# A change to a kernel

A Trainium2 kernel in raw Bass. Each change is traced through the code before it is run; then its result is given, and at the end why.

## The inputs

From the reference program:

~~~python
D_MODEL = 1024
BATCH = 1
SEQ = 256
DEPTH = 1
CTX_LEN = 256
GRID_W = 64
D_MIX = D_MODEL
HEAD_DIM = 64
D_POOL = D_MIX // 4
D_RWKV = (D_MIX - D_POOL) // 2
D_HGRN = D_MIX - D_POOL - D_RWKV
POOL_WINDOWS = (2, 4, 8, 16)
N_POOL_GROUPS = len(POOL_WINDOWS)
POOL_GROUP = D_POOL // N_POOL_GROUPS
H_RWKV = D_RWKV // HEAD_DIM
H_HGRN = D_HGRN // HEAD_DIM
LORA_W = 64
LORA_A = 64
N_DIR = 2
HGRN_CHUNK = 32
D_RWKV_IN = 3 * D_RWKV + N_DIR * (LORA_W + LORA_A)
D_IN = D_POOL + D_RWKV_IN + 2 * D_HGRN + N_DIR * D_HGRN + D_MIX
ALPHA = float((2 * DEPTH) ** 0.25)
BETA = float((8 * DEPTH) ** -0.25)
LN_EPS = 1e-5
GN_EPS = 64e-5
RMS_EPS = 1e-6
DEPTH_2 = 2
SB_HEADS = 8
FOX_HEADS = 8
DSA_HEADS = 8
DSA_KV_HEADS = 2
DSA_GROUP = DSA_HEADS // DSA_KV_HEADS
IDX_HEADS = 4
IDX_DIM = 64
BRANCH_WIDTH = SB_HEADS * HEAD_DIM
N_BRANCH = 3
D_FF = 4 * D_MODEL
ROPE_THETA = 500000.0
ROT_DIM = HEAD_DIM // 4
Q_BLOCK = 128
TOPK_MAX = 256
NORM_EPS = 1e-6
COL_TOTAL = sum(COL_SIZES)
def setup_inputs(seed=0):
    out = dict(first_inputs(seed))
    for name, value in second_inputs(seed + 1).items():
        if name != "x":
            out[name + "_2"] = value
    return out
def setup_inputs(seed=0):
    import zlib
    import numpy as np
    out = dict(_drawn_inputs(seed))
    spreads = {}
    factors = {'rwkv_a0': 4.52,
     'rwkv_gn_g': 3.821,
     'rwkv_gn_b': 5.895,
     'hgrn_norm_g': 3.7,
     'g_final_2': 7.443,
     'pool_scale': 3.165}
    for name, (base, spread) in spreads.items():
        noise = np.random.default_rng([zlib.crc32(name.encode()), seed]).standard_normal(out[name].shape)
        drawn = base * np.exp(spread * noise) if base else spread * noise
        out[name] = jnp.asarray(drawn.astype(out[name].dtype))
    for name, factor in factors.items():
        out[name] = (out[name] * factor).astype(out[name].dtype)
    return out
~~~

## The kernel

This version passes the check below. Parts that the changes do not touch are left out, as marked.

~~~python
import collections
from contextlib import ExitStack
import numpy as np
import concourse.bass as bass
from concourse import mybir
F32 = mybir.dt.float32
I32 = mybir.dt.int32
ALU = mybir.AluOpType
ACT = mybir.ActivationFunctionType
AX = mybir.AxisListType.X
P = 128
D = 1024
KT = D // P
T = 256
HALF = 64
MODC = 3 * D
N_RW = 384
JT = N_RW // P
# ... lines 19 to 29 left out
SLOTS = 3
NB = 8
CONST = {}
FIRST_CONST = 3 * P
def constants():
# ... lines 35 to 53 left out
    for g, win in enumerate((2, 4, 8, 16)):
        left, right = win // 2, win - 1 - win // 2
        row, x = np.arange(P) // 64, np.arange(P) % 64
        lo, hi = np.maximum(x - left, 0), np.minimum(x + right, 63)
# ... lines 58 to 75 left out
STACK_A = [("mod_b", 24), ("rwkv_w0", 6), ("rwkv_a0", 6), ("rwkv_k_k", 3), ("rwkv_k_a", 3), ("rwkv_r_k", 6),
           ("rwkv_gn_g", 3), ("rwkv_gn_b", 3), ("hgrn_lb_logits", 6), ("hgrn_norm_g", 3), ("pool_scale", 2),
           ("ln_g", 8), ("ln_b", 8), ("rwkv_shift", 33)]
STACK_B = [("g_mix_2", 16), ("g_mlp_2", 16), ("g_final_2", 8)]
ROWS_A = sum(n for _, n in STACK_A)
ROWS_B = sum(n for _, n in STACK_B)
COL = {}
for _n, (_name, _rows) in enumerate(STACK_A + STACK_B):
# ... lines 84 to 93 stand in the diff
            [(0, 0, 512)], [(0, 512, 512)], [(0, 1024, 512)],
            [(0, 1536, 512)], [(0, 2048, 512)], [(0, 2560, 512)]] + [[(0, 4172 + 512 * n, 512)] for n in range(6)]
N_IN = len(LAYER_IN)
# ... lines 97 to 106 stand in the diff
        self.filled = sem(name + "_filled")
        self.emptied = {"A": sem(name + "_emptied_act"), "D": sem(name + "_emptied_dve")}
        self.at = {g: k for k, (g, _) in enumerate(plan) if g}
        self.n_filled = sum(1 for g, _ in plan if g)
        self.n_emptied = {e: sum(1 for g, x in plan if g and x == e) for e in "AD"}
        assert not loops or len(plan) % banks == 0
    def bank(self, g):
        return self.first + self.at[g] % self.banks
    def _full(self, g):
        return sum(1 for x, _ in self.plan[:self.at[g] + 1] if x)
    def _empty(self, g):
        e = self.plan[self.at[g]][1]
        return e, sum(1 for x, y in self.plan[:self.at[g] + 1] if x and y == e)
    def start(self, eng, which):
        if self.loops:
            sem, n = (self.filled, self.n_filled) if which == "P" else (self.emptied[which], self.n_emptied[which])
            eng.sem_inc(sem, n)
    def wait_filled(self, eng, g, it=0, before=0):
        n = self._full(g) + (0 if before or not self.loops else self.n_filled)
        eng.wait_ge(self.filled, it * self.n_filled + n)
    def wait_emptied(self, eng, g, it=0, before=0):
        e, n = self._empty(g)
        n += 0 if before or not self.loops else self.n_emptied[e]
        eng.wait_ge(self.emptied[e], it * self.n_emptied[e] + n)
    def wait_free(self, pe, g, it=0):
        k, before = self.at[g] - self.banks, 0
        while k < 0 or not self.plan[k][0]:
            if k < 0:
                if not self.loops or before:
                    return
                k, before = k + len(self.plan), 1
            else:
                k -= self.banks
        self.wait_emptied(pe, self.plan[k][0], it, before)
    def wait_all(self, eng):
        for e in "AD":
            if self.n_emptied[e]:
                eng.wait_ge(self.emptied[e], self.n_emptied[e] * (self.loops + 1 if self.loops else 1))
class Pool:
    def __init__(self, sem, name, plan, first, banks):
        self.filled = sem(name + "_filled")
        self.emptied = {"A": sem(name + "_emptied_act"), "D": sem(name + "_emptied_dve")}
        self.first, self.at, self.fill, self.empty, self.before = first, {}, {}, {}, {}
        at, held, met = 0, [None] * banks, {"A": 0, "D": 0}
        for g, e, n in plan:
            at = (at + at % n) % banks
            met[e] += 1
            self.at[g], self.fill[g], self.empty[g] = at, len(self.fill) + 1, (e, met[e])
            self.before[g] = [h for h in held[at:at + n] if h]
            held[at:at + n] = [g] * n
            at = (at + n) % banks
        self.met = met
    def bank(self, g):
        return self.first + self.at[g]
    def wait_filled(self, eng, g):
        eng.wait_ge(self.filled, self.fill[g])
    def wait_emptied(self, eng, g):
        e, n = self.empty[g]
        eng.wait_ge(self.emptied[e], n)
    def wait_free(self, pe, g):
        for e in "AD":
            last = [self.empty[h][1] for h in self.before[g] if self.empty[h][0] == e]
            if last:
                pe.wait_ge(self.emptied[e], max(last))
    def wait_all(self, eng):
# ... lines 172 to 188 stand in the diff
        steps.append((x, met[x] // n, met[x] % n))
# ... lines 190 to 193 left out
def run_streams(**streams):
    for x, _, _ in order_of_streams():
        next(streams[x])
# ... lines 197 to 205 stand in the diff
    "I": [x for l in range(1, 7) for x in ([(f"i{l}{d}", "A", 1) for d in range(2)],
                                           [(f"{y}{l}{d}", "D", 1) for d in range(2) for y in ("xt" if l < 6 else "x")])],
# ... lines 208 to 216 left out
def pool_of(x, j, k):
# ... lines 218 to 221 left out
    return {"T": "tail", "E": "prepare", "Y": "prepare", "N": "hgrn", "Q": "hgrn", "H": "hgrn", "M": "out"}.get(x, "rwkv")
def plan_of(pool):
# ... lines 224 to 233 stand in the diff
def plan_layer():
    p = [("ss1", "A", 1), ("qc0", "A", 1), ("qc1", "A", 1), ("kc", "A", 1), ("qi", "A", 1), ("vc", "A", 1), ("ki", "A", 1), ("wi", "D", 1),
# ... lines 236 to 252 left out
class LayerPool(Pool):
    def wait_filled(self, eng, g, l):
        Pool.wait_filled(self, eng, (g, l))
    def wait_emptied(self, eng, g, l):
        Pool.wait_emptied(self, eng, (g, l))
    def wait_free(self, pe, g, l):
        Pool.wait_free(self, pe, (g, l))
    def bank(self, g, l):
        return Pool.bank(self, (g, l))
# ... lines 262 to 266 left out
def build(nc, a, out, first=True, second=True, dump=None):
    ctx = ExitStack()
    with ctx:
        sems = {}
        def sem(name):
            if name not in sems:
                sems[name] = ctx.enter_context(nc.semaphore(name))
            return sems[name]
        arena = ctx.enter_context(nc.sbuf_tensor("arena", [P, 207 * 256], F32))
        top = [0]
        def take(n, shape=None):
            v = arena[:, top[0]:top[0] + n]
            top[0] += n
            assert top[0] <= 207 * 256, top[0]
            if shape:
                names = "abcd"[:len(shape)]
                v = v.rearrange("p (" + " ".join(names) + ") -> p " + " ".join(names),
                                **{x: s for x, s in zip(names, shape)})
            return v
        psum = ctx.enter_context(nc.psum_tensor("psum", [P, NB, 512], F32))
        ring = take(SLOTS * KT * 512, (SLOTS, KT, 512))
        const = take(N_CONST)
        cols = take(ROWS_A + ROWS_B)
        xr = take(KT * T, (KT, T))
        cos, sin = take(T), take(T)
# ... lines 292 to 298 left out
        def cst(name):
            o, n, of_layers = CONST[name]
            return (const2 if of_layers else const)[:, o:o + n]
# ... lines 302 to 305 left out
        us = take(11 * 512, (11, 512))
# ... lines 307 to 315 left out
        modc = take(48, (24, 2))
        silu_c = take(16, (KT, 2))
# ... lines 318 to 321 left out
        pos_i = take(T).bitcast(I32)
        dmid, nmid, ecol = take(8, (2, 4)), take(8, (2, 4)), take(16, (2, 2, 4))
        share = top[0]
        hq = take(JT * T, (JT, T))
        hi = take(JT * 512, (JT, 512))
        hz = take(6 * 512, (6, 512))
# ... lines 328 to 335 left out
        se = take(2 * T, (2, T))
# ... lines 337 to 346 left out
        cross = iback.rearrange("p (h d t) -> p h d t", h=2, d=2)
# ... lines 348 to 355 stand in the diff
        assert top[0] <= late
# ... lines 357 to 363 stand in the diff
        top[0] = late
        xt = take(KT * 512, (KT, 512))
        pv = take(2 * T, (2, T))
        pooled = take(2 * T, (2, T))
        top[0] = base
        ht = take(KT * T, (KT, T))
        gt = take(24 * T, (24, T))
# ... lines 371 to 400 left out
        assert KT * T + 32 * T <= (2 * KT + 36) * T
# ... lines 402 to 408 stand in the diff
        hg = Pool(sem, "hgrn", plan_of("hgrn"), 6, 2)
        wo = Pool(sem, "mixed_out", [(f"wo{n}", "D", 1) for n in range(4)], 4, 4)
        rd = Banks(sem, "read", PLAN_READ)
        ly = LayerPool(sem, "layer", [((g, l), e, n) for l in range(LAYERS) for g, e, n in plan_layer()], 0, NB)
        en = Banks(sem, "end", PLAN_END)
        s_slot = [sem(f"slot{s}_landed") for s in range(SLOTS)]
        s_used = sem("chunks_used")
        s_const = sem("constants_landed")
        s_tables = sem("tables_landed")
        s_in = sem("inputs_landed")
        s_out = sem("out_landed")
        def bank(b, g, l=None):
            return psum[:, b.bank(g) if l is None else b.bank(g, l), :]
        def two(b, g, n0=0, n1=512, rows=slice(0, P), l=None):
# ... lines 423 to 434 left out
        def ht_flat(k):
            return ht[:, k, :]
# ... lines 437 to 443 stand in the diff
            return dict(xr=xr, ht=ht)
        N_SMALL = len(STACK_A) + len(STACK_B) + 6
        block = ctx.enter_context(nc.Block())
# ... lines 447 to 473 stand in the diff
                else:
                    before, end = divmod(l * LAYER_CHUNKS + i - SLOTS, LAYER_CHUNKS)
                    if CHUNK_ENDS[end]:
                        ly.wait_filled(sp, CHUNK_ENDS[end], before)
                    else:
                        sp.wait_ge(sem("down_read"), 6 * before + (end - 28 - (end > 31)) + 1)
                for dst, src in pieces:
                    sp.dma_start(dst, src).then_inc(s_slot[n % SLOTS], 16)
# ... lines 482 to 562 left out
        def prepare_tensor(pe, j, take_bank, turn):
            for x, w, src in (("w", wup, us[:, 9, :]), ("a", aup, us[:, 10, :])):
                if x == "w" and j == 0:
                    pe.wait_ge(sem("tanh_ready"), 1)
# ... lines 567 to 570 left out
                    yield
# ... lines 572 to 578 stand in the diff
            for d in range(2):
                mm = pe.matmul(b[:, 0:T], cst("blocks"), bt[:, d, :], start=d == 0, stop=d == 1)
# ... lines 581 to 583 left out
        def score_tensor(pe, j, take_bank, turn):
# ... lines 585 to 596 left out
            if j == 0:
                tl.wait_all(pe)
# ... lines 599 to 1014 left out
        def _(pe):
            ident, ones, blocks = cst("ident"), cst("ones"), cst("blocks")
            def used():
                pe.drain().then_inc(s_used, 1)
            def take_bank(b, g, it=None):
                if it is None:
                    b.wait_free(pe, g)
                else:
                    b.wait_free(pe, g, it)
                return bank(b, g, it)
            def turn(dst, src):
                n = src.shape[0]
                return pe.transpose(dst, src, ident[0:n, 0:n])
            def parameter_columns():
                pe.wait_ge(s_in, 16 * N_SMALL)
                for g, st, n in (("colsA", stackA, ROWS_A), ("colsB", stackB, ROWS_B)):
                    turn(take_bank(setup, g)[:, 0:n], st[0:n, :]).then_inc(setup.filled, 1)
            def raw_latent():
                pe.wait_ge(sem("x_landed"), 32)
                for g in range(4):
                    b = take_bank(setup, f"xr{g}")
                    for k in range(2):
                        for m in range(2):
                            o = k * T + m * P
                            mm = turn(b[:, o:o + P], x4[:, 2 + m, (2 * g + k) * P:(2 * g + k + 1) * P])
                    mm.then_inc(setup.filled, 1)
            pe.wait_ge(s_const, 16)
            pe.wait_ge(sem("c_landed"), 32)
# ... lines 1043 to 1088 stand in the diff
                        for t in range(2):
                            for k in range(KT):
# ... lines 1091 to 1097 stand in the diff
                            mm = pe.matmul(b[:, 0:T], xt[:, k, T + m * P:T + (m + 1) * P], w[:, k, 0:T], start=k == 0, stop=k == KT - 1)
# ... lines 1099 to 1110 stand in the diff
                        for gg in range(2):
                            g = 2 * n + gg
                            for m in range(2):
                                mm = pe.matmul(b[gg * HALF:(gg + 1) * HALF, m * P:(m + 1) * P], pv[:, m, g * HALF:(g + 1) * HALF],
# ... lines 1115 to 1122 stand in the diff
                        tl.wait_emptied(pe, f"pool{n}_0")
                        for gg in range(2):
# ... lines 1125 to 1130 stand in the diff
                    yield
                run_streams(T=tail_tensor(), E=turns_of(prepare_tensor, pe, take_bank, turn), S=turns_of(score_tensor, pe, take_bank, turn),
                            L=turns_of(full_tensor, pe, take_bank, turn), I=turns_of(inverse_tensor, pe, take_bank, turn),
                            C=turns_of(chain_tensor, pe, take_bank, turn), Y=turns_of(read_tensor, pe, take_bank, turn),
                            H=turns_of(hgrn_tensor, pe, take_bank, turn), Q=turns_of(hgrn_out_tensor, pe, take_bank, turn),
# ... lines 1136 to 1142 stand in the diff
                                       skip_group_check=True)
# ... lines 1144 to 1158 left out
            else:
                pe.sem_inc(s_used, len(FIRST))
                pe.wait_ge(setup.emptied["D"], 1)
                pe.sem_inc(setup.filled, 4)
# ... lines 1163 to 1260 left out
        def prepare_scalar(act, j, copy, done, emptied):
# ... lines 1262 to 1288 left out
            act.drain()
# ... lines 1290 to 1293 left out
            for d in range(2):
                act.wait_ge(sem("e_cumulated"), 2 * j + d + 1)
                for c in range(4):
                    q = slice(c * P, (c + 1) * P)
                    act.activation(sw[:, d, q], sw[:, d, q], ACT.Exp, scale=-DECAY, bias=dmid[:, d, c:c + 1])
                    if c >= 2:
# ... lines 1300 to 1305 stand in the diff
                done("e_decays")
# ... lines 1307 to 1309 left out
        def score_scalar(act, j, copy, done, emptied):
            if j == 0:
                act.wait_ge(sem("zeroed"), 1)
            def tokens(g, dst):
# ... lines 1314 to 1412 left out
        def _(act):
            def copy(dst, src, scale=1.0):
                return act.activation(dst, src, ACT.Copy, scale=scale)
            def done(name):
                act.drain().then_inc(sem(name), 1)
            def emptied(b, ins):
# ... lines 1419 to 1432 stand in the diff
                done("silu_ready")
# ... lines 1434 to 1489 stand in the diff
                            Y=turns_of(read_scalar, act, copy, done, emptied), H=turns_of(hgrn_scalar, act, copy, done, emptied),
                            Q=turns_of(hgrn_out_scalar, act, copy, done, emptied), N=turns_of(rwkv_out_scalar, act, copy, done, emptied),
                            M=nothing(len(GROUPS["M"])))
                act.activation(rstd_ln[:, 0:1], one_, ACT.Ln)
                for k in range(KT):
                    act.wait_ge(sem("centred"), k + 1)
                    act.activation(sq[:, k, :], xr[:, k, :], ACT.Square).then_inc(sem("ln_squared"), 1)
                rd.wait_filled(act, "lnvar")
                emptied(rd, act.activation(rstd_ln, bank(rd, "lnvar")[:, 0:T], ACT.Ln, bias=eps(LN_EPS), scale=1.0 / D))
                act.drain()
# ... lines 1500 to 1516 left out
        def gained(dve, gain, ready, ks):
            for k in ks:
                dve.tensor_scalar(raw[:, k, :], xr[:, k, :], gain[:, k:k + 1], None, ALU.mult).then_inc(sem(ready), 1)
        def normed(dve, fence, ready):
            dve.reciprocal(rsq, rsq)
# ... lines 1522 to 1535 stand in the diff
            dve.wait_ge(sem("lb_exp"), 1)
# ... lines 1537 to 1541 left out
            fence()
# ... lines 1543 to 1549 stand in the diff
                if t < JT:
# ... lines 1551 to 1560 left out
            for d in range(2):
                o = COL["rwkv_r_k"] + JT * d
                dve.tensor_copy(rc[:, :, 3 + d:4 + d], cols[:, o:o + JT].unsqueeze(2))
            fence()
# ... lines 1565 to 1579 stand in the diff
                        S=turns_of(score_vector, dve, done, emptied, bc, fence), L=turns_of(full_vector, dve, done, emptied, bc, fence),
                        I=turns_of(inverse_vector, dve, done, emptied, bc, fence), C=turns_of(chain_vector, dve, done, emptied, bc, fence),
                        Y=turns_of(read_vector, dve, done, emptied, bc, fence), H=turns_of(hgrn_vector, dve, done, emptied, bc, fence),
# ... lines 1583 to 1585 left out
            for n in range(4):
                wo.wait_filled(dve, f"wo{n}")
                for t in range(2):
                    k = 2 * n + t
                    ins = dve.scalar_tensor_tensor(xr[:, k, :], bank(wo, f"wo{n}")[:, t * T:(t + 1) * T], modc[:, 2 * KT + k, 0:1],
                                                   xr[:, k, :], ALU.mult, ALU.add)
                    ins.then_inc(sem("summed"), 1)
            rd.wait_filled(dve, "lnsum")
            fence()
            for k in range(KT):
                dve.scalar_tensor_tensor(xr[:, k, :], bank(rd, "lnsum")[:, 0:T], -1.0 / D, xr[:, k, :], ALU.mult, ALU.add).then_inc(
                    sem("centred"), 1)
            fence()
            dve.sem_inc(rd.emptied["D"], 1)
            dve.wait_ge(sem("ln_scaled"), 1)
            gain = cols[:, COL["g_mix_2"]:COL["g_mix_2"] + KT]
# ... lines 1602 to 1606 left out
        def prepare_vector(dve, j, done, emptied, bc, fence):
# ... lines 1608 to 1640 left out
            done("e_bonus")
# ... lines 1642 to 1647 stand in the diff
                dve.scalar_tensor_tensor(la[:, d, :], la[:, d, :], -1.0, cl[:, d, :], ALU.mult, ALU.mult)
# ... lines 1649 to 1828 left out
        def layer_vector(dve, l, done, emptied, bc, fence):
# ... lines 1830 to 1926 left out
            for b_ in range(3):
                for n in range(4):
# ... lines 1929 to 1931 left out
                    gate = gt[:, 8 * b_ + 2 * n:8 * b_ + 2 * n + 2, :]
# ... lines 1933 to 1967 left out
        def _(dve):
            def done(name):
                dve.drain().then_inc(sem(name), 1)
            def emptied(b, ins):
                ins.then_inc(b.emptied["D"], 1)
# ... lines 1973 to 1982 left out
            setup.wait_filled(dve, "colsC")
            emptied(setup, dve.tensor_copy(ccol, bank(setup, "colsC")[:, 0:16].rearrange("p (s k) -> p s k", s=2)))
            done("c_columns")
            dve.wait_ge(sem("x_landed"), 32)
# ... lines 1987 to 1993 left out
            for g in range(4):
                setup.wait_filled(dve, f"xr{g}")
                emptied(setup, dve.tensor_copy(xr[:, 2 * g:2 * g + 2, :], bank(setup, f"xr{g}").rearrange("p (a t) -> p a t", a=2)))
            if first:
                dve.wait_ge(sem("std_ready"), 1)
                dve.reciprocal(rstd4, rstd4)
                fence()
# ... lines 2001 to 2029 stand in the diff
            emptied(setup, dve.tensor_copy(cols[:, ROWS_A:], bank(setup, "colsB")[:, 0:ROWS_B]))
# ... lines 2031 to 2033 left out
            else:
                dve.sem_inc(sem("residual_ready"), KT)
# ... lines 2036 to 2071 left out
~~~

## The check

Each version is built for the chip and then run in the instruction-level simulator with its race detector on. The run must end, and the outputs must be finite and agree with the reference within bounds. A version can fail by a data race, a semaphore race, a deadlock, NaN or inf, wrong values, a read of memory that it has not written, or a refusal by the build. The simulator fills memory that was never written with NaN and refuses most reads of bytes that still belong to an earlier tile.

## Change 1, to the kernel above

~~~diff
--- before.py
+++ after.py
@@ -84,10 +84,11 @@
     COL[_name] = sum(n for _, n in (STACK_A + STACK_B)[:_n])
 def rows_of(w, k0, k1, c0, c1):
     return w[k0 * P:k1 * P, c0:c1].rearrange("(k p) n -> p k n", p=P)
-FIRST = ([("mod_w", 512 * n, 512 * n + 512) for n in range(6)]
-         + [("w_in", a, b) for a, b in ((256, 768), (768, 1280), (1280, 1664), (1664, 2176), (2176, 2688),
-                                        (2688, 3200), (0, 256), (3200, 3712), (3712, 4224))]
-         + [("w_out", 0, 512), ("w_out", 512, 1024)])
+FIRST = [("mod_w", 0, 512, 0), ("mod_w", 512, 1024, 1), ("mod_w", 1024, 1536, 2), ("mod_w", 1536, 2048, 0),
+         ("w_in", 256, 768, 1), ("w_in", 768, 1280, 2), ("w_in", 1280, 1664, 0),
+         ("w_in", 1664, 2176, 2), ("w_in", 2176, 2688, 0), ("w_in", 2688, 3200, 2),
+         ("w_in", 0, 256, 0), ("mod_w", 2048, 2560, 2), ("mod_w", 2560, 3072, 0), ("w_in", 3200, 3712, 2), ("w_in", 3712, 4224, 0),
+         ("w_out", 0, 512, 1), ("w_out", 512, 1024, 0)]
 LAYER_IN = [[(0, 3080, 512)],
             [(0, 3592, 64), (64, 3592, 64), (128, 3656, 64), (192, 3656, 64), (256, 3848, 256)],
             [(0, 3720, 128), (128, 4104, 64), (192, 4104, 64), (256, 4168, 4), (260, 3072, 8), (324, 3072, 8)],
@@ -97,10 +98,12 @@
 LAYER_CHUNKS = N_IN + 3 + 2 + 8 + 8
 assert LAYER_CHUNKS % SLOTS == 0
 PIECES = [1] * len(FIRST) + [len(x) for x in LAYER_IN] + [1] * (LAYER_CHUNKS - N_IN)
+SLOT = [x[3] for x in FIRST] + [n % SLOTS for n in range(len(FIRST), len(FIRST) + LAYER_CHUNKS)]
 def landed(n):
-    return 16 * sum(PIECES[m] for m in range(n % SLOTS, n + 1, SLOTS))
+    return 16 * sum(PIECES[m] for m in range(n + 1) if SLOT[m] == SLOT[n])
 SLOT_PER_LAYER = [16 * sum(PIECES[len(FIRST) + i] for i in range(LAYER_CHUNKS) if (len(FIRST) + i) % SLOTS == s)
                   for s in range(SLOTS)]
+USERS_BEFORE = [max([m for m in range(n) if SLOT[m] == SLOT[n]], default=-1) + 1 for n in range(len(FIRST) + SLOTS)]
 class Banks:
     def __init__(self, sem, name, plan, loops=0, first=0, banks=NB):
         self.plan, self.loops, self.first, self.banks = plan, loops, first, banks
@@ -172,17 +175,17 @@
         for e in "AD":
             if self.met[e]:
                 eng.wait_ge(self.emptied[e], self.met[e])
-TAIL = "TETETEETEEHEHTEHEHTHETH"
+TAIL = "TTETETTTTTTTTETETEETEEHTETEHTHTHTETHTEH"
 def order_of_streams():
     turns, steps = list(TAIL), []
     for j in range(JT):
         more = j + 1 < JT
-        turns += list("SSS" + "ILHIHILHIHILHIHL")
+        turns += list("SSS" + "ILHILHILHILH")
         if more:
             n = "N" if j else ""
-            turns += list(f"IEQ{n}IEQ{n}IEQ{n}IEIEQ{n}EQ{n}IEQ{n}" + "CECHCHECHCHECHCHC" + "Y")
+            turns += list("IEHIEH" + f"IEQ{n}IEQ{n}IQ{n}IEQ{n}IEQ{n}IQ{n}" + "CECEHCEHCEHCHCHECHCE" + "Y")
         else:
-            turns += list("IQNIQNIQNIQNQNIQNIM" + "CMCMCMCMCMCMCMCM" + "YMNNMNMNNMMMMN")
+            turns += list("IHIH" + "IQNIQNIQNIQNIQNIQNM" + "CMCMCMCMCMCMCMCM" + "YMNNMNMNNMMMMN")
     met = collections.Counter()
     for x in turns:
         n = len(GROUPS[x])
@@ -197,9 +200,10 @@
     for x in streams.values():
         assert next(x, None) is None
 GROUPS = {
-    "T": [[("pv0", "D", 1), ("pv1", "D", 1)], [("g0", "A", 1)], [("g1", "A", 1)], [("pool0", "A", 1), ("pool1", "A", 1)],
-          [("g2", "A", 1)], [("pmix0", "D", 1), ("pmix1", "D", 1)], [("g3", "A", 1)]],
-    "E": [[("w0", "A", 1), ("w1", "A", 1)], [("a0", "A", 1), ("a1", "A", 1), ("kk", "A", 1)], [], [], [], [], [], [], [("bonus", "D", 1)], []],
+    "T": [[(f"fh{t}", "A", 1)] for t in range(12)]
+         + [[("pv0", "D", 1), ("pv1", "D", 1)], [("gt0", "D", 1)], [("pool0", "A", 1), ("pool1", "A", 1)], [("gt1", "D", 1)],
+            [("g0", "A", 1)], [("g1", "A", 1)], [("pmix0", "D", 1), ("pmix1", "D", 1)], [("g2", "A", 1)], [("g3", "A", 1)]],
+    "E": [[("w0", "A", 1), ("w1", "A", 1)], [("a0", "A", 1), ("a1", "A", 1), ("kk", "A", 1)], [], [], [], [], [], [], [], [], [("bonus", "D", 1)], []],
     "S": [[("vtok", "A", 1)] + [(f"{x}{d}", "A", 1) for d in range(2) for x in ("ktok", "btok")],
           [(f"{x}{d}", e, 2) for d in range(2) for x, e in (("up", "D"), ("low", "A"))], [(f"t0{d}", "A", 1) for d in range(2)]],
     "L": [[(f"lk{d}", "D", 2)] for d in range(2)] + [[(f"akb{d}", "D", 2)] for d in range(2)],
@@ -224,10 +228,9 @@
     return [(f"{g}_{j}", e, n) for x, j, k in order_of_streams() for g, e, n in GROUPS[x][k] if pool_of(x, j, k) == pool]
 def padded(plan, banks=NB):
     return plan + [(None, None)] * (-len(plan) % banks)
-PLAN_SETUP = ([("colsC", "D")] + [(f"mod{n}", "A") for n in range(4)] + [(f"xr{g}", "D") for g in range(4)]
-              + [(f"mod{n}", "A") for n in range(4, 6)]
-              + [("colsA", "D"), ("colsB", "D"), ("modT", "D")] + [(f"xt{k}", "A") for k in range(KT)]
-              + [(f"u{t}", "D") for t in range(11)] + [(f"fh{t}", "A") for t in range(12)])
+PLAN_SETUP = ([("colsC", "D"), ("mod0", "A"), ("mod1", "A")] + [(f"xr{g}", "D") for g in range(4)] + [("mod2", "A"), ("mod3", "A")]
+              + [("colsA", "D"), ("colsB", "D"), ("modT", "D")] + [(f"u{t}", "D") for t in range(11)])
+PLAN_TOKENS = [(f"xt{k}", "AD"[k % 2], 1) for k in range(KT)]
 PLAN_READ = [("lnsum", "D"), ("lnvar", "A")]
 PAIRS = [(x, p) for x in "BAC" for p in range(HEADS // 2)]
 FOX_ROWS = 72
@@ -348,8 +351,8 @@
         ktok, hstate = take(4 * P, (2, 2, P)), take(2 * P, (2, P))
         end_first = top[0]
         slots = [ring[:, n].rearrange("p k n -> p (k n)") for n in range(SLOTS)]
-        sw, la, cl, km = [slots[0][:, n * 1024:(n + 1) * 1024].rearrange("p (d t) -> p d t", d=2) for n in range(4)]
-        nd, n6, xh, xth = [slots[1][:, n * 1024:(n + 1) * 1024].rearrange("p (d u t) -> p d u t", d=2, t=HALF) for n in range(4)]
+        sw, la, cl, km = [slots[1][:, n * 1024:(n + 1) * 1024].rearrange("p (d t) -> p d t", d=2) for n in range(4)]
+        nd, n6, xh, xth = [slots[0][:, n * 1024:(n + 1) * 1024].rearrange("p (d u t) -> p d u t", d=2, t=HALF) for n in range(4)]
         xf, lkm = [slots[2][:, n * 2048:(n + 1) * 2048].rearrange("p (d u t) -> p d u t", d=2, t=P) for n in range(2)]
         top[0] = safe
         rstd_ln = take(T)
@@ -357,7 +360,7 @@
         top[0] = share
         x4 = take(4 * D, (4, D))
         stackA, stackB, stackC = take(P), take(P), take(P)
-        mrow = take(MODC)
+        mrow = take(2 * D)
         stats = take(4 * 12, (4, 2, 6))
         mv = take(8, (4, 2))
         assert top[0] <= late
@@ -402,7 +405,8 @@
         raw = arena[:, raw0:raw0 + KT * T].rearrange("p (k t) -> p k t", t=T)
         gfb = arena[:, raw0 + 4 * T:raw0 + 8 * T]
         fin = arena[:, base + KT * T:base + KT * T + 2 * D].rearrange("p (m n) -> p m n", m=2)
-        setup = Banks(sem, "setup", PLAN_SETUP)
+        setup = Banks(sem, "setup", PLAN_SETUP, first=4, banks=4)
+        xp = Pool(sem, "tokens", PLAN_TOKENS, 0, 4)
         tl = Pool(sem, "tail", plan_of("tail"), 0, 4)
         rw = Pool(sem, "rwkv", plan_of("rwkv"), 0, 4)
         ep = Pool(sem, "prepare", plan_of("prepare"), 4, 2)
@@ -437,7 +441,7 @@
         def seqs(ap):
             return ap.rearrange("p (s t) -> p s t", t=T)
         def use_chunk(pe, n, l=0):
-            s = n % SLOTS
+            s = SLOT[n]
             pe.wait_ge(s_slot[s], l * SLOT_PER_LAYER[s] + landed(n))
             return ring[:, s]
         def vars_of():
@@ -447,27 +451,28 @@
         @block.sync
         def _(sp):
             sp.dma_start(const[:, 0:FIRST_CONST], a["const"][:, 0:FIRST_CONST]).then_inc(s_const, 16)
-            for n, (w, c0, c1) in enumerate(FIRST):
-                if not first:
-                    sp.sem_inc(s_slot[n % SLOTS], 16)
-                    if n == 1:
-                        sp.dma_start(const[:, FIRST_CONST:], a["const"][:, FIRST_CONST:]).then_inc(s_tables, 16)
-                    continue
-                if n >= SLOTS:
-                    sp.wait_ge(s_used, n - SLOTS + 1)
+            for n, (w, c0, c1, s) in enumerate(FIRST):
+                if USERS_BEFORE[n]:
+                    sp.wait_ge(s_used, USERS_BEFORE[n])
+                if n == 2:
+                    for i, name in enumerate(("ctx", "x")):
+                        sp.dma_start(x4[:, 2 * i:2 * i + 2, :], a[name][0].rearrange("(m p) d -> p m d", p=P)).then_inc(sem("x_landed"), 16)
+                if n == 6:
+                    sp.dma_start(const[:, FIRST_CONST:], a["const"][:, FIRST_CONST:]).then_inc(s_tables, 16)
                 if n == 15:
                     ep.wait_filled(sp, f"btok1_{JT - 1}")
                     rw.wait_filled(sp, f"akb1_{JT - 1}")
                 if n == 16:
                     rw.wait_emptied(sp, f"x61_{JT - 1}")
-                sp.dma_start(ring[:, n % SLOTS, :, 0:c1 - c0], rows_of(a[w][0], 0, KT, c0, c1)).then_inc(
-                    s_slot[n % SLOTS], 16)
-                if n == 1:
-                    sp.dma_start(const[:, FIRST_CONST:], a["const"][:, FIRST_CONST:]).then_inc(s_tables, 16)
+                k0 = 0
+                if n == 0:
+                    k0 = KT // 2
+                    sp.dma_start(ring[:, s, 0:k0, 0:c1 - c0], rows_of(a[w][0], 0, k0, c0, c1)).then_inc(sem("first_half_landed"), 16)
+                sp.dma_start(ring[:, s, k0:KT, 0:c1 - c0], rows_of(a[w][0], k0, KT, c0, c1)).then_inc(s_slot[s], 16)
             def chunk(l, i, pieces):
                 n = len(FIRST) + i
                 if l == 0 and i < SLOTS:
-                    sp.wait_ge(s_used, n - SLOTS + 1)
+                    sp.wait_ge(s_used, USERS_BEFORE[n])
                     if i == 0:
                         rw.wait_emptied(sp, f"u31_{JT - 1}")
                         rw.wait_filled(sp, f"y_{JT - 1}")
@@ -572,7 +577,7 @@
             pe.wait_ge(sem("e_squared"), j + 1)
             pe.matmul(take_bank(ep, f"kk_{j}"), cst("blocks"), rn, start=True, stop=True).then_inc(ep.filled, 1)
             yield
-            for _ in range(6):
+            for _ in range(8):
                 yield
             pe.wait_ge(sem("e_bonus"), j + 1)
             b = take_bank(ep, f"bonus_{j}")
@@ -1043,46 +1048,49 @@
             turn(take_bank(setup, "colsC")[:, 0:16], stackC[0:16, :]).then_inc(setup.filled, 1)
             if first:
                 pe.wait_ge(sem("silu_ready"), 1)
-                for n in range(6):
-                    if n == 4:
-                        raw_latent()
-                    w = use_chunk(pe, n)
+                def modulation(n):
+                    w = ring[:, SLOT[n]]
                     b = take_bank(setup, f"mod{n}")
                     for k in range(KT):
+                        if n == 0 and k == 0:
+                            pe.wait_ge(sem("first_half_landed"), 16)
+                        elif k == (0 if n else KT // 2):
+                            use_chunk(pe, n)
                         mm = pe.matmul(b[0:2, :], silu_c[:, k, :], w[:, k, :], start=k == 0, stop=k == KT - 1)
                     mm.then_inc(setup.filled, 1)
                     used()
+                def normalised(ks):
+                    for k in ks:
+                        b = take_bank(xp, f"xt{k}")
+                        for m in range(4):
+                            mm = turn(b[:, m * P:(m + 1) * P], x4[:, m, k * P:(k + 1) * P])
+                        mm.then_inc(xp.filled, 1)
+                modulation(0)
+                modulation(1)
+                raw_latent()
+                modulation(2)
+                pe.wait_ge(sem("tokens_normalised"), 1)
+                normalised(range(KT // 2))
+                modulation(3)
                 parameter_columns()
                 b = take_bank(setup, "modT")
-                setup.wait_emptied(pe, "mod5")
-                for t in range(24):
+                setup.wait_emptied(pe, "mod3")
+                for t in range(2 * KT):
                     mm = turn(b[:, 2 * t:2 * t + 2], mrow[0:2, t * P:(t + 1) * P])
                 mm.then_inc(setup.filled, 1)
-                pe.wait_ge(s_tables, 16)
-                pe.wait_ge(sem("tokens_normalised"), 1)
-                for k in range(KT):
-                    b = take_bank(setup, f"xt{k}")
-                    for m in range(4):
-                        mm = turn(b[:, m * P:(m + 1) * P], x4[:, m, k * P:(k + 1) * P])
-                    mm.then_inc(setup.filled, 1)
-                def project(g, w, c0, n0=0, n1=512):
-                    b = take_bank(setup, g)
+                normalised(range(KT // 2, KT))
+                def project(b, t, n, w, c0):
+                    n0 = T if t < JT else 0
                     for k in range(KT):
-                        if g == "u0":
-                            setup.wait_emptied(pe, f"xt{k}")
-                        mm = pe.matmul(b[:, n0:n1], w[:, k, c0:c0 + P], xt[:, k, n0:n1], start=k == 0, stop=k == KT - 1)
+                        if n == 4 and t == 0:
+                            xp.wait_emptied(pe, f"xt{k}")
+                        mm = pe.matmul(b[:, n0:512], w[:, k, c0:c0 + P], xt[:, k, n0:512], start=k == 0, stop=k == KT - 1)
                     return mm
                 for chunk in range(3):
-                    w = use_chunk(pe, 6 + chunk)
+                    w = use_chunk(pe, 4 + chunk)
                     for t in range(4 if chunk < 2 else 3):
-                        project(f"u{4 * chunk + t}", w, t * P, T if 4 * chunk + t < JT else 0).then_inc(setup.filled, 1)
+                        project(take_bank(setup, f"u{4 * chunk + t}"), 4 * chunk + t, 4 + chunk, w, t * P).then_inc(setup.filled, 1)
                     used()
-                for chunk in range(3):
-                    w = use_chunk(pe, 9 + chunk)
-                    for t in range(4):
-                        project(f"fh{4 * chunk + t}", w, t * P, T if 4 * chunk + t < JT else 0).then_inc(setup.filled, 1)
-                    used()
-                setup.wait_all(pe)
                 def tail_tensor():
                     def gate(n, w):
                         b = take_bank(tl, f"g{n}_0")
@@ -1091,7 +1099,22 @@
                                 mm = pe.matmul(b[:, t * T:(t + 1) * T], w[:, k, (2 * (n % 2) + t) * P:(2 * (n % 2) + t + 1) * P],
                                                xt[:, k, T:2 * T], start=k == 0, stop=k == KT - 1)
                         mm.then_inc(tl.filled, 1)
-                    w = use_chunk(pe, 12)
+                    for t in range(12):
+                        if t % 4 == 0:
+                            w = use_chunk(pe, 7 + t // 4)
+                        project(take_bank(tl, f"fh{t}_0"), t, 7 + t // 4, w, t % 4 * P).then_inc(tl.filled, 1)
+                        if t % 4 == 3:
+                            used()
+                        yield
+                    def gain(i):
+                        w = use_chunk(pe, 11 + i)
+                        b = take_bank(tl, f"gt{i}_0")
+                        for n in range(4):
+                            for k in range(KT):
+                                mm = pe.matmul(b[:, 2 * n:2 * n + 2], w[:, k, n * P:(n + 1) * P], silu_c[:, k, :], start=k == 0, stop=k == KT - 1)
+                        mm.then_inc(tl.filled, 1)
+                        used()
+                    w = use_chunk(pe, 10)
                     for m in range(2):
                         b = take_bank(tl, f"pv{m}_0")
                         for k in range(KT):
@@ -1099,12 +1122,9 @@
                         mm.then_inc(tl.filled, 1)
                     used()
                     yield
-                    w = use_chunk(pe, 13)
-                    gate(0, w)
+                    gain(0)
                     yield
-                    gate(1, w)
-                    used()
-                    yield
+                    pe.wait_ge(s_tables, 16)
                     tl.wait_emptied(pe, "pv1_0")
                     for n in range(2):
                         b = take_bank(tl, f"pool{n}_0")
@@ -1115,8 +1135,13 @@
                                                cst(f"pool{g}"), start=True, stop=True)
                         mm.then_inc(tl.filled, 1)
                     yield
-                    w = use_chunk(pe, 14)
-                    gate(2, w)
+                    gain(1)
+                    yield
+                    w = use_chunk(pe, 13)
+                    gate(0, w)
+                    yield
+                    gate(1, w)
+                    used()
                     yield
                     for n in range(2):
                         b = take_bank(tl, f"pmix{n}_0")
@@ -1125,6 +1150,9 @@
                             h = slice(gg * HALF, (gg + 1) * HALF)
                             mm = pe.matmul(b[h, 0:T], pw[h, n, :], pooled[h, n, :], start=True, stop=True)
                         mm.then_inc(tl.filled, 1)
+                    yield
+                    w = use_chunk(pe, 14)
+                    gate(2, w)
                     yield
                     gate(3, w)
                     used()
@@ -1136,7 +1164,7 @@
                             N=turns_of(rwkv_out_tensor, pe, take_bank, turn), M=mixed_out_tensor(pe))
                 pe.wait_ge(sem("y_mixed"), JT)
                 for n in range(4):
-                    w = ring[:, (15 + n // 2) % SLOTS]
+                    w = ring[:, SLOT[15 + n // 2]]
                     for t in range(2):
                         c = (2 * (n % 2) + t) * P
                         mm = pe.matmul(bank(wo, f"wo{n}")[:, t * T:(t + 1) * T], w[:, 4, c:c + P], mix[:, 4, :], start=False, stop=True,
@@ -1300,6 +1328,7 @@
                         act.activation(pl[:, d, (c - 2) * P:(c - 1) * P], cl[:, d, q], ACT.Exp, scale=-DECAY, bias=dmid[:, d, c:c + 1])
                 act.activation(ecol[:, j % 2, d], ecol[:, j % 2, d], ACT.Exp)
                 act.drain()
+                yield
                 for c in range(4):
                     q = slice(c * P, (c + 1) * P)
                     act.activation(cl[:, d, q], cl[:, d, q], ACT.Exp, scale=DECAY, bias=nmid[:, d, c:c + 1])
@@ -1419,14 +1448,12 @@
                 ins.then_inc(b.emptied["A"], 1)
             def angles():
                 act.wait_ge(sem("angles_ready"), 1)
-                act.activation(sin, ht_flat(0), ACT.Sin)
-                act.activation(cos, ht_flat(1), ACT.Sin)
+                act.activation(sin, se[:, 0, :], ACT.Sin)
+                act.activation(cos, se[:, 1, :], ACT.Sin)
                 done("rotary_ready")
             for n, name in enumerate(("c", "c_ctx")):
                 v = a[name] if name == "c_ctx" else a[name].rearrange("b n -> (b n)")
                 act.dma_start(stackC[KT * n:KT * (n + 1), :], v.rearrange("(t p) -> t p", p=P)).then_inc(sem("c_landed"), 16)
-            for n, name in enumerate(("ctx", "x")):
-                act.dma_start(x4[:, 2 * n:2 * n + 2, :], a[name][0].rearrange("(m p) d -> p m d", p=P)).then_inc(sem("x_landed"), 16)
             if first:
                 act.wait_ge(sem("c_columns"), 1)
                 act.activation(silu_c, ccol.rearrange("p s k -> p k s"), ACT.Silu)
@@ -1434,56 +1461,56 @@
                 act.wait_ge(sem("stats_ready"), 1)
                 act.activation(rstd4.unsqueeze(2), mv[:, :, 1:2], ACT.Sqrt, bias=eps(LN_EPS))
                 done("std_ready")
-                for n in range(6):
+                for n in range(4):
                     setup.wait_filled(act, f"mod{n}")
                     emptied(setup, copy(mrow[0:2, 512 * n:512 * n + 512], bank(setup, f"mod{n}")[0:2, :]))
-                angles()
                 act.wait_ge(sem("modulation_ready"), 1)
-                for k in range(KT):
-                    setup.wait_filled(act, f"xt{k}")
-                    b = bank(setup, f"xt{k}")
+                for k in range(0, KT, 2):
+                    xp.wait_filled(act, f"xt{k}")
+                    b = bank(xp, f"xt{k}")
                     for s in range(2):
                         ins = act.activation(xt[:, k, s * T:(s + 1) * T], b[:, s * T:(s + 1) * T], ACT.Identity,
                                              bias=modc[:, k, 1 - s:2 - s], scale=modc[:, KT + k, 1 - s:2 - s])
-                    emptied(setup, ins)
+                    emptied(xp, ins)
                 act.wait_ge(sem("lb_shifted"), 1)
                 act.activation(lbw, lbw, ACT.Exp)
                 done("lb_exp")
-                for t in range(12):
-                    if t == 4:
-                        act.wait_ge(sem("shifted"), 1)
-                        act.activation(us[:, 9, :], us[:, 9, :], ACT.Tanh)
-                        done("tanh_ready")
-                    setup.wait_filled(act, f"fh{t}")
-                    b = bank(setup, f"fh{t}")
-                    if t < 3:
-                        ins = copy(hq[:, t, :], b[:, T:2 * T])
-                    elif t < 6:
-                        ins = copy(hi[:, t - 3, :], b)
-                    else:
-                        ins = copy(hz[:, t - 6, :], b)
-                    emptied(setup, ins)
+                angles()
+                act.wait_ge(sem("shifted"), 1)
+                act.activation(us[:, 9, :], us[:, 9, :], ACT.Tanh)
+                done("tanh_ready")
                 def tail_scalar():
                     def gate(n):
                         tl.wait_filled(act, f"g{n}_0")
                         emptied(tl, act.activation(mix[:, 2 * n:2 * n + 2, :], bank(tl, f"g{n}_0").rearrange("p (a t) -> p a t", a=2), ACT.Silu))
+                    for t in range(12):
+                        tl.wait_filled(act, f"fh{t}_0")
+                        b = bank(tl, f"fh{t}_0")
+                        if t < 3:
+                            ins = copy(hq[:, t, :], b[:, T:2 * T])
+                        elif t < 6:
+                            ins = copy(hi[:, t - 3, :], b)
+                        else:
+                            ins = copy(hz[:, t - 6, :], b)
+                        emptied(tl, ins)
+                        yield
+                    yield
+                    yield
+                    for n in range(2):
+                        tl.wait_filled(act, f"pool{n}_0")
+                        emptied(tl, copy(pooled[:, n, :], bank(tl, f"pool{n}_0")[:, 0:T]))
+                    yield
                     yield
                     gate(0)
                     yield
                     gate(1)
                     yield
-                    for n in range(2):
-                        tl.wait_filled(act, f"pool{n}_0")
-                        emptied(tl, copy(pooled[:, n, :], bank(tl, f"pool{n}_0")[:, 0:T]))
                     yield
                     gate(2)
-                    yield
                     yield
                     gate(3)
                     yield
                 act.wait_ge(sem("columns_ready"), 1)
-                act.wait_ge(s_used, 13)
-                act.drain()
                 run_streams(T=tail_scalar(), E=turns_of(prepare_scalar, act, copy, done, emptied),
                             S=turns_of(score_scalar, act, copy, done, emptied), L=turns_of(full_scalar, act, copy, done, emptied),
                             I=turns_of(inverse_scalar, act, copy, done, emptied), C=turns_of(chain_scalar, act, copy, done, emptied),
@@ -1522,14 +1549,44 @@
             fence()
             for k in range(KT):
                 dve.tensor_tensor(ht[:, k, :], raw[:, k, :], rsq, ALU.mult).then_inc(sem(ready), 1)
+        def angles_vector(dve, done, fence):
+            dve.wait_ge(s_tables, 16)
+            ang, turns = se[:, 0, :], se[:, 1, :]
+            dve.tensor_copy(ang, pos_i)
+            fence()
+            dve.tensor_scalar(ang, ang, cst("freq"), None, ALU.mult)
+            fence()
+            dve.tensor_scalar(turns, ang, float(0.5 / np.pi), None, ALU.mult)
+            big = float(3 << 22)
+            for x in (big, -big):
+                fence()
+                dve.tensor_scalar(turns, turns, x, None, ALU.add)
+            two_pi_hi = 6.28125
+            for x in (two_pi_hi, float(2 * np.pi - two_pi_hi)):
+                fence()
+                dve.scalar_tensor_tensor(ang, turns, -x, ang, ALU.mult, ALU.add)
+            fence()
+            dve.tensor_scalar(ang, ang, 3.1415925, -3.1415925, ALU.min, ALU.max)
+            fence()
+            dve.scalar_tensor_tensor(turns, ang, -1.0, ang, ALU.mult, ALU.max)
+            fence()
+            dve.tensor_scalar(turns, turns, -1.0, float(np.pi / 2), ALU.mult, ALU.add)
+            done("angles_ready")
         def first_vector(dve, done, emptied, bc, fence):
             setup.wait_filled(dve, "modT")
             mb = cols[:, COL["mod_b"]:COL["mod_b"] + 24]
-            emptied(setup, dve.tensor_tensor(modc, bank(setup, "modT")[:, 0:48].rearrange("p (a b) -> p a b", b=2),
-                                             mb.unsqueeze(2).to_broadcast([P, 24, 2]), ALU.add))
+            emptied(setup, dve.tensor_tensor(modc[:, 0:2 * KT], bank(setup, "modT")[:, 0:4 * KT].rearrange("p (a b) -> p a b", b=2),
+                                             mb[:, 0:2 * KT].unsqueeze(2).to_broadcast([P, 2 * KT, 2]), ALU.add))
             fence()
             dve.tensor_scalar(modc[:, KT:2 * KT, :], modc[:, KT:2 * KT, :], 1.0, None, ALU.add)
             done("modulation_ready")
+            for k in range(1, KT, 2):
+                xp.wait_filled(dve, f"xt{k}")
+                b = bank(xp, f"xt{k}")
+                for s in range(2):
+                    ins = dve.tensor_scalar(xt[:, k, s * T:(s + 1) * T], b[:, s * T:(s + 1) * T], modc[:, KT + k, 1 - s:2 - s],
+                                            modc[:, k, 1 - s:2 - s], ALU.mult, ALU.add)
+                emptied(xp, ins)
             lg = cols[:, COL["hgrn_lb_logits"]:COL["hgrn_lb_logits"] + 6]
             dve.tensor_tensor(lbw, lg, lg, ALU.subtract)
             done("lb_shifted")
@@ -1543,7 +1600,7 @@
             dve.tensor_scalar(lbc[:, :, 0:1], lbw.unsqueeze(2), 0.0, None, ALU.max)
             fence()
             dve.tensor_scalar(lbc[:, :, 1:2], lbc[:, :, 0:1], -1.0, 1.0, ALU.mult, ALU.add)
-            dve.wait_ge(sem("rotary_ready"), 1)
+            angles_vector(dve, done, fence)
             for t in range(11):
                 setup.wait_filled(dve, f"u{t}")
                 b, u = seqs(bank(setup, f"u{t}")), seqs(us[:, t, :])
@@ -1565,15 +1622,29 @@
             dve.tensor_scalar(rc[:, :, 2:3], rc[:, :, 2:3], -1.0, 1.0, ALU.mult, ALU.add)
             done("columns_ready")
             def tail_vector():
+                def gain(i):
+                    tl.wait_filled(dve, f"gt{i}_0")
+                    r = slice(2 * KT + 4 * i, 2 * KT + 4 * i + 4)
+                    emptied(tl, dve.tensor_tensor(modc[:, r], bank(tl, f"gt{i}_0")[:, 0:8].rearrange("p (a b) -> p a b", b=2),
+                                                  mb[:, r].unsqueeze(2).to_broadcast([P, 4, 2]), ALU.add))
+                for _ in range(12):
+                    yield
                 for m in range(2):
                     tl.wait_filled(dve, f"pv{m}_0")
                     emptied(tl, dve.tensor_copy(pv[:, m, :], bank(tl, f"pv{m}_0")[:, 0:T]))
-                for _ in range(5):
-                    yield
+                yield
+                gain(0)
+                yield
+                yield
+                gain(1)
+                yield
+                yield
+                yield
                 for n in range(2):
                     tl.wait_filled(dve, f"pmix{n}_0")
                     emptied(tl, dve.scalar_tensor_tensor(mix[:, n, :], bank(tl, f"pmix{n}_0")[:, 0:T], col("pool_scale", n),
                                                          mix[:, n, :], ALU.mult, ALU.mult))
+                yield
                 yield
                 yield
             run_streams(T=tail_vector(), E=turns_of(prepare_vector, dve, done, emptied, bc, fence),
@@ -1642,6 +1713,7 @@
             yield
             for d in range(2):
                 dve.tensor_tensor(la[:, d, :], kn, la[:, d, :], ALU.mult)
+                yield
                 dve.wait_ge(sem("e_decays"), 2 * j + d + 1)
                 dve.tensor_tensor(km[:, d, :], km[:, d, :], cl[:, d, :], ALU.mult)
                 fence()
@@ -2001,29 +2073,6 @@
                 for i in range(4):
                     dve.tensor_scalar(x4[:, i, :], x4[:, i, :], mv[:, i, 0:1], rstd4[:, i:i + 1], ALU.subtract, ALU.mult)
                 done("tokens_normalised")
-            dve.wait_ge(s_tables, 16)
-            dve.wait_ge(s_in, 16 * N_SMALL)
-            ang, turns = ht[:, 0, :], ht[:, 1, :]
-            dve.tensor_copy(ang, pos_i)
-            fence()
-            dve.tensor_scalar(ang, ang, cst("freq"), None, ALU.mult)
-            fence()
-            dve.tensor_scalar(turns, ang, float(0.5 / np.pi), None, ALU.mult)
-            big = float(3 << 22)
-            for x in (big, -big):
-                fence()
-                dve.tensor_scalar(turns, turns, x, None, ALU.add)
-            two_pi_hi = 6.28125
-            for x in (two_pi_hi, float(2 * np.pi - two_pi_hi)):
-                fence()
-                dve.scalar_tensor_tensor(ang, turns, -x, ang, ALU.mult, ALU.add)
-            fence()
-            dve.tensor_scalar(ang, ang, 3.1415925, -3.1415925, ALU.min, ALU.max)
-            fence()
-            dve.scalar_tensor_tensor(turns, ang, -1.0, ang, ALU.mult, ALU.max)
-            fence()
-            dve.tensor_scalar(turns, turns, -1.0, float(np.pi / 2), ALU.mult, ALU.add)
-            done("angles_ready")
             setup.wait_filled(dve, "colsA")
             emptied(setup, dve.tensor_copy(cols[:, 0:ROWS_A], bank(setup, "colsA")[:, 0:ROWS_A]))
             setup.wait_filled(dve, "colsB")
~~~

### Trace

1. Hunks in order.
- `FIRST` gains slot numbers; mod_w chunks 4 and 5 move to indices 11 and 12. `SLOT`, `landed` and `USERS_BEFORE` follow.
- `TAIL`, the j-loop strings and `GROUPS` T and E change. `PLAN_SETUP` shrinks and `PLAN_TOKENS` is new.
- `sw..km` move to slot 1 and `nd..xth` to slot 0. `mrow` shrinks to 2·D.
- `setup` takes banks 4-7 and `xp` banks 0-3.
- SP loop: x on the SP queue, tables at n=6, chunk 0 in halves.
- PE: `modulation`, `normalised`, `project`, `gain` and the new tail order; `setup.wait_all(pe)` goes.
- ACT and DVE: odd `xt` tiles go to DVE, angles use `se`, `fh` joins the tail, `s_used >= 13` and a drain go, and E gets two more steps.

2. Slots. By index 0..16 they are 0,1,2,0,1,2,0,2,0,2,0,2,0,2,0,1,0. `USERS_BEFORE` gives n=3:1, 4:2, 5:3, 6:4, 7:6, 8:7, 9:8, 10:9, 11:10, 12:11, 13:12, 14:13, 15:5, 16:15, 17:14, 18:17, 19:16. PE calls `used()` for 0-3, 4-6, 7-9, 10 (pv), 11 and 12 (gains), 13 and 14 (gates): index order. Each reload therefore waits for its slot's last reader. Indices 17, 18 and 19 use slots 2, 0 and 1, so `SLOT_PER_LAYER` still fits. Chunk 0's first half has its own semaphore, so no wait can be met by the wrong half. Closed.

3. Is there a start-up cycle? PE runs mod0, mod1, raw_latent, mod2, four normalised tiles, then mod3. raw_latent needs x, which SP issues at n=2 with no user wait. xr2 (plan index 5) needs mod0 emptied. ACT reaches that after `std_ready`, which needs only x and DVE's stats. `tokens_normalised` needs xr3 filled, which PE issued earlier. That wait also orders raw_latent's reads of `x4` before DVE's in-place write. Tables at n=6 need s_used 4, which mod3 supplies without tables. No cycle.

4. Setup banks. Plan indices: mod3 8 (bank 4), colsA 9, colsB 10, modT 11 (bank 7), u0 12 (bank 4), u8 20 (bank 4), u9 21 (bank 5), u10 22 (bank 6). modT writes 32 columns and DVE reads `[:, 0:4 * KT]` = 32. PE waits `setup.wait_emptied(pe, "mod3")` before transposing `mrow`, whose 2048 columns match four copies of 512.

5. With `setup.wait_all(pe)` gone, can banks 4 and 5 be overwritten? The first E step runs `pe.wait_ge(sem("tanh_ready"), 1)`. ACT signals that after `shifted`, which DVE sends once `us[:, 9]` exists, so u8 and u9 are drained. The exact place of `shifted` after u10 is left out. hgrn bank 6 comes only at the first H, well after `columns_ready`.

6. Banks 0-3. xt4 waits for xt0 emptied by ACT, xt5 for xt1 by DVE. Chunk 4, t=0 waits `xp.wait_emptied` for all eight k, so fh0 enters bank 0 after both engines have left banks 0-3. Odd tiles compute b·scale + shift with the same `modc` columns, one PSUM input and two [P,1] fp32 scalars: legal on VectorE.

7. Stream counts. T has 12 + 9 = 21 groups. PE yields 12 + 9, ACT 12 + 2 + 1 + 1 + 5 = 21, DVE 12 + 9. E has 12 groups: PE 2 + 8 + the rest, while ACT and DVE each gain one yield per d. In the j loop: I is 4+2+6 = 12, L is 4, C is 8, E is 2+4+6 = 12, Q is 6. H is 4+2+6 for a middle j and 4+2 for the last, leaving 6 for the tail as in the old string. No disagreement is found.

8. Slot aliases. `sw..km` in slot 1 are written in E; slot 1's last weight reader is chunk 4. E's first data come from PE matmuls issued after chunk 4's, and the Trainium skill's TensorE page says matmuls complete in program order, so the removed `s_used >= 13` is not needed there. `nd..xth` in slot 0 follow chunk 14 (g3). All T steps precede S, and the data that S puts into `nd`, `n6` and `xth` are filled by later matmuls. Slot 2's last user is now 13, earlier than before. The site that signals `zeroed` is left out. Reloads 15 and 16 keep the waits that matched these aliases under the old numbers.

9. Angles in `se`. DVE writes `se` after modT and xt7 were filled, so PE has finished `x4`, the stacks and `mrow`. `pos_i` is covered through PE's `s_in` wait and colsA. ACT reads after `angles_ready`. DVE has no `rotary_ready` wait, but ACT computes sin and cos before the tanh that gates E, so later writers of `se` sit behind that chain. Can ACT and DVE lock? ACT: even xt, lb_exp, angles. DVE: odd xt, lb_shifted, wait lb_exp, angles. They advance alternately.

10. Gains. `gain(i)` writes columns 2n:2n+2 of one bank, one complete group after another. Starting a group clears bits, not data, so earlier columns stay. DVE adds the bias into `modc[:, 16+4i:20+4i]`, the columns mrow used to supply. `silu_c` lies before `share`, outside the overlay. The read for `wo` is the same engine, far later, behind fences.

11. Tables. `pe.wait_ge(s_tables, 16)` stands before `cst("pool…")`. DVE waited for tables in `angles_vector`.

12. Pool order. tl banks: pv0 0, pv1 1, gt0 2, pool0 3, pool1 0, gt1 1, g0 2, g1 3, pmix0 0, pmix1 1, g2 2, g3 3. DVE's pmix op reads `mix[:, n, :]`, written by ACT in `gate(0)`. Earlier, g0 preceded the pool copies on ACT, so PE's wait for pool emptied carried it. Now the pool copies precede g0. pmix0's bank waits on pool1 and pmix1's on gt1, so neither covers g0. Is anything else between? `TAIL` places two H steps between g0 and pmix. An ACT-to-DVE or ACT-to-PE hand-off there, ACT being in order, would cover the write. Those H bodies are left out, so this edge stays open.

13. fh copies. ACT writes `hq`, `hi`, `hz` over dead `x4`; each comes after an fh fill, behind all x4 transposes. The H readers start after the T and E steps that hand ACT results on. The removed drain is replaced by `done`, which drains in tanh and E.

14. Weighing. Slots, counts, banks, gains and start-up close on printed lines. The riskiest access is DVE's read of `mix[:, n, :]` in pmix, whose old cover is gone and whose new one can only lie in the two H steps between. Hand-offs in hgrn preparation are likely, since ScalarE and VectorE alternate there. The forecast is a pass, with a data race on `mix` as the main alternative.

Verdict before the run: it passes the check (chance of passing: 60 in 100).

### Result

The version failed with a data race.

~~~text
RaceCondition: Single-core race (core 0)
READ(arena) without proper synchronization with prior op WRITE(arena) which is Activation instruction #35, but this READ is only synchronized with Activation instructions through #33.
Prior Instruction I-7614 : ACT Activation wait:S[tail_filled]>=10 out=[dt.float32@arena_set+33278:[[52992, 128], [1, 512]]] in=[dt.float32@psum_set+512:[[4096, 128], [1, 512]], 0, 1, 0] func=ActivationFunctionType.Copy  update:S[tail_emptied_act]++1
Current Instruction I-7623 : ACT Activation out=[dt.float32@arena_set+39165:[[52992, 128], [-1, 256]]] in=[dt.float32@arena_set+33278:[[52992, 128], [1, 256]], 0, 1, 0] func=ActivationFunctionType.Sigmoid 
~~~

## Trying a fix

The `Copy` waits for `tail_filled` >= 10, and `fh0` to `fh9` are the first ten fills, so it is `fh9`, writing `hz[:, 3, :]`. The later `Sigmoid`, also on ACT, reads its first 256 columns, in an E step. ACT is known finished only through #33, two before #35: `fh11` reuses the bank of `fh7`, so its fill proves `fh7` read out and nothing later. `emptied` informs PE, not a later ACT read. The change moved these copies into the tail and removed the `act.drain()` that followed them. An ACT drain after `fh11` covers `hq`, `hi` and `hz` at once. The same reorder removed another cover: PE's banks for pmix no longer wait for g0, so DVE's read of `mix` needs its own wait.

~~~diff
--- before.py
+++ after.py
@@ -1494,4 +1494,6 @@
                             ins = copy(hz[:, t - 6, :], b)
                         emptied(tl, ins)
+                        if t == 11:
+                            act.drain()
                         yield
                     yield
@@ -1641,4 +1643,5 @@
                 yield
                 yield
+                tl.wait_emptied(dve, "g0_0")
                 for n in range(2):
                     tl.wait_filled(dve, f"pmix{n}_0")
~~~

The drain stands after all twelve copies and before this `Sigmoid`, so the `Sigmoid` finds every `hz` write finished. The added wait counts an ACT increment from two T steps before pmix, which needs nothing from DVE's pmix step, so no cycle arises. No yield, bank or space total changes. The remaining risk is a second race that this one hid, in the left-out bodies of H or E, whose interleaving the change also altered. Chance of passing: 72 in 100.

The patched version passed the check.

The pass bears out the missing order on ACT: `act.drain()` after `fh11` cures the `hz` race, though the patched version was not run on a chip. "DVE's read of `mix` needs its own wait" is not shown: the left-out H bodies between g0 and pmix may already order it. That hunk is a guess at them, was tested by no run alone and may add more order than needed.

## Why change 1 failed

The rule is the checker's, as its message gives it: queue order on one engine does not synchronize a read with that engine's earlier write. In the passing kernel the twelve copies stood before the streams, and `act.wait_ge(s_used, 13)` and `act.drain()` followed them.

For the chip, the Trainium skill's VectorE page measures stale same-engine reads between consecutive ops, one of them of a ScalarE accumulator output, and on VectorE one intervening op removed it. `TAIL` puts the fh10 and fh11 copies between, so harm at this distance is unsettled.

The trace in hindsight. Step 13 went wrong: "The removed drain is replaced by `done`, which drains in tanh and E". The tanh `done("tanh_ready")` stands before `tail_scalar` starts, so it drains none of the fh copies. E steps do drain between the last copy and the first H, but this `Sigmoid` runs in an E step ahead of those drains. Covering `x4` against PE was checked, but the ACT write to ACT read of `hz` was not.

The printed diff shows it: `act.drain()` deleted, the copies moved past it, no fence added in their loop, and E steps on ACT in the same streams.

Step 8 dealt with the `s_used >= 13` wait of that removed pair only for slot reuse. Step 12 left the `mix` edge open and step 14 ranked it as the main risk. The message named `hz` instead, and the patched version carries a wait for `mix`, so neither run shows whether that edge was ever at fault. The slot, bank and stream counts of steps 2, 7 and 12 recount correctly.

To carry over. When a change deletes a `drain()` or moves writes past one on the same engine (TensorE's matmuls apart), list that engine's own later reads and writes of those bytes and find between each pair a drain, or a semaphore wait that proves the earlier write finished. A semaphore that only another engine waits on does not serve, unless the first engine then waits, before the later access, on something that engine signals after its wait.
